# A change to a kernel

A Trainium2 kernel in Tile for eight cores. Each change is traced through the code before it is run; then its result is given, and at the end why.

## The inputs

From the reference program:

~~~python
D_MODEL = 1024
BATCH = 1
SEQ = 2048
DEPTH = 1
DEC_BATCH = 1
DEC_SEQ = 256
PAST_LEN = 128
D_PLE = 256
CHUNK = 64
N_DIR = 2
EPS = 1e-6
GLA_HEADS = 4
GLA_KEY = D_MODEL // 2
GLA_VAL = D_MODEL
GLA_DK = GLA_KEY // GLA_HEADS
GLA_DV = GLA_VAL // GLA_HEADS
GLA_RANK = 16
GLA_TAU = 16.0
SSD_WIDTH = D_MODEL
SSD_HEADDIM = 64
SSD_HEADS = SSD_WIDTH // SSD_HEADDIM
SSD_GROUPS = 4
SSD_HPG = SSD_HEADS // SSD_GROUPS
SSD_STATE = 128
SSD_CONV = 5
SSD_XBC = SSD_WIDTH + 2 * SSD_GROUPS * SSD_STATE
MIX_WIDTH = GLA_VAL + SSD_WIDTH
SPLIT_SIZES = (GLA_KEY, GLA_KEY, GLA_VAL, GLA_VAL, N_DIR * GLA_RANK,
               SSD_WIDTH, SSD_XBC, N_DIR * SSD_HEADS)
IN_WIDTH = (2 * GLA_KEY + 2 * GLA_VAL + N_DIR * GLA_RANK
            + SSD_WIDTH + SSD_XBC + N_DIR * SSD_HEADS)
kernel_name = "hybrid_gla_ssd_parallel_encoder"
_drawn_inputs = setup_float32
def setup_float32(seed: int = 0) -> dict:
    key = jax.random.key(0)
    ks = jax.random.split(key, 24)
    nrm = jax.random.normal
    f32 = jnp.float32
    dt0 = jnp.exp(jax.random.uniform(ks[12], (DEPTH, N_DIR, SSD_HEADS), f32,
                                     float(np.log(1e-3)), float(np.log(1e-1))))
    return {
        "x_prompt": nrm(ks[0], (BATCH, SEQ, D_MODEL), f32),
        "x_sample": nrm(ks[1], (DEC_BATCH, DEC_SEQ, D_MODEL), f32),
        "p_prompt": nrm(ks[2], (DEPTH, BATCH, SEQ, D_PLE), f32),
        "p_sample": nrm(ks[3], (DEPTH, DEC_BATCH, DEC_SEQ, D_PLE), f32),
        "norm_g": 1.0 + 0.02 * nrm(ks[4], (DEPTH, D_MODEL), f32),
        "w_in": nrm(ks[5], (DEPTH, D_MODEL, IN_WIDTH), f32) * D_MODEL ** -0.5,
        "w_gla_gate": nrm(ks[6], (DEPTH, N_DIR, GLA_RANK, GLA_KEY), f32) * GLA_RANK ** -0.5,
        "b_gla_gate": 0.1 * nrm(ks[7], (DEPTH, N_DIR, GLA_KEY), f32),
        "gla_onorm_g": 1.0 + 0.02 * nrm(ks[8], (DEPTH, GLA_DV), f32),
        "conv_w": nrm(ks[9], (DEPTH, SSD_CONV, SSD_XBC), f32) * SSD_CONV ** -0.5,
        "conv_b": 0.02 * nrm(ks[10], (DEPTH, SSD_XBC), f32),
        "dt_bias": dt0 + jnp.log(-jnp.expm1(-dt0)),
        "a_log": jnp.log(jax.random.uniform(ks[11], (DEPTH, N_DIR, SSD_HEADS), f32, 1.0, 16.0)),
        "d_skip": 1.0 + 0.1 * nrm(ks[13], (DEPTH, SSD_HEADS), f32),
        "ssd_norm_g": 1.0 + 0.02 * nrm(ks[14], (DEPTH, SSD_WIDTH), f32),
        "w_out": nrm(ks[15], (DEPTH, MIX_WIDTH, D_MODEL), f32) * MIX_WIDTH ** -0.5,
        "w_ple_gate": nrm(ks[16], (DEPTH, D_MODEL, D_MODEL), f32) * D_MODEL ** -0.5,
        "w_ple_proj": nrm(ks[17], (DEPTH, D_PLE, D_MODEL), f32) * D_PLE ** -0.5,
        "ple_norm_g": 1.0 + 0.02 * nrm(ks[18], (DEPTH, D_MODEL), f32),
        "final_norm_g": 1.0 + 0.02 * nrm(ks[19], (D_MODEL,), f32),
    }
def setup_float32(seed=0):
    import zlib
    import numpy as np
    out = dict(_drawn_inputs(seed))
    spreads = {}
    factors = {'norm_g': 2.942,
     'b_gla_gate': 4.23,
     'gla_onorm_g': 23.759,
     'conv_b': 20.976,
     'ssd_norm_g': 42.888,
     'ple_norm_g': 200.0,
     'final_norm_g': 22.763,
     'd_skip': 63.655}
    for name, (base, spread) in spreads.items():
        noise = np.random.default_rng([zlib.crc32(name.encode()), seed]).standard_normal(out[name].shape)
        drawn = base * np.exp(spread * noise) if base else spread * noise
        out[name] = __import__('jax').numpy.asarray(drawn.astype(out[name].dtype))
    for name, factor in factors.items():
        out[name] = (out[name] * factor).astype(out[name].dtype)
    return out
def setup_inputs():
    return {k: jnp.asarray(v).astype(jnp.bfloat16) for k, v in setup_float32(0).items()}
~~~

## The kernel

This version passes the check below. Parts that the changes do not touch are left out, as marked.

~~~python
import contextlib
import numpy as np
import ml_dtypes
import concourse.bass as bass
from concourse import mybir
from concourse.expressions import smax, smin
from concourse.replica_groups import get_cc_xor_peer_info
BF = mybir.dt.bfloat16
F32 = mybir.dt.float32
AF = mybir.ActivationFunctionType
ALU = mybir.AluOpType
EPS = 1e-6
NT = 288
CH = [(0, 32), (32, 128), (160, 128)]
GROUPS = [list(range(8))]
def input_shard_spec():
    return {}
def _consts():
    i = np.arange(128)
    P, F = i[:, None], i[None, :]
    cols, off, n = [], {}, 0
    def put(name, a):
        nonlocal n
        full = np.zeros((128, a.shape[1]), np.float32)
        full[: a.shape[0]] = a
        off[name] = n
        n += a.shape[1]
        cols.append(full)
    f = lambda c: c.astype(np.float32)
    put("id", np.eye(128))
    put("le", f(P <= F))
    put("ge", f(P >= F))
    put("gt", f(P > F))
    put("lt", f(P < F))
    for T in (32, 128):
        mid = T // 2
        p, q = np.arange(T)[:, None], np.arange(T)[None, :]
        one = np.ones((T, 1))
        s = -1.0 / 16.0
        put("cf%d" % T, s * (f(p <= q) - f(p < mid)))
        put("cb%d" % T, s * (f(p >= q) - f(p >= mid)))
        put("xf%d" % T, s * np.concatenate([f(p < mid), f(p >= mid), one], 1))
        put("xb%d" % T, s * np.concatenate([f(p >= mid), f(p < mid), one], 1))
    put("ind", f((F // 64) == P))
    return np.concatenate(cols, 1).astype(ml_dtypes.bfloat16), off, n
def _sel():
    t = np.zeros((8, 128, 37), np.float32)
    for r in range(8):
        o = 0 if r == 0 else 2
        for i in range(32):
            t[r, i + o, i] = 1.0
        if r > 0:
            t[r, 0, 32] = t[r, 1, 33] = 1.0
        if r < 7:
            t[r, 34, 34] = t[r, 35, 35] = 1.0
            t[r, :, 36] = 1.0
    return t.astype(ml_dtypes.bfloat16)
def _weave(*streams):
    live = [[g, n] for g, n in streams]
    while live:
        for s in list(live):
            for _ in range(s[1]):
                if next(s[0], "end") == "end":
                    live.remove(s)
                    break
def _mix(main, side, n, other=None, every=1):
    i = 0
    while next(main, "end") != "end":
        for _ in range(n):
            next(side, None)
        i += 1
        if other and i % every == 0:
            next(other, None)
class _Ordered:
    def __init__(self, engine, after):
        self.engine, self.after, self.prev, self.on = engine, after, None, False
    def start(self):
        self.on = True
    def _keep(self, i):
        if self.on:
            if self.prev is not None:
                self.after(i, self.prev)
            self.prev = i
        return i
    def matmul(self, *a, **k):
        return self._keep(self.engine.matmul(*a, **k))
    def transpose(self, *a, **k):
        return self._keep(self.engine.transpose(*a, **k))
def kernel(tc, ins, outs):
    nc = tc.nc
    pid = nc.partition_id()
    cnp, co, ncol = _consts()
    cdr = nc.inline_tensor(cnp, name="kconst")
    fdr = nc.inline_tensor(_sel(), name="kflags")
    V, S_, G = nc.vector, nc.scalar, nc.gpsimd
    w_in = ins["w_in"][0].rearrange("(k p) n -> p k n", p=128)
    es = contextlib.ExitStack()
    with es:
        cp = es.enter_context(tc.tile_pool(name="const", bufs=1))
        ap = es.enter_context(tc.tile_pool(name="act", bufs=1))
        pp = es.enter_context(tc.tile_pool(name="ps", bufs=5, space=bass.MemoryType.PSUM))
        tp = es.enter_context(tc.tile_pool(name="tmp", bufs=2))
        wst = es.enter_context(tc.tile_pool(name="wst", bufs=4))
        ss_ = contextlib.ExitStack()
        xp = ss_.enter_context(tc.tile_pool(name="xch", bufs=1))
        stp = ss_.enter_context(tc.tile_pool(name="stp", bufs=4))
        def after(a, b):
            tc.add_manual_dep(a.ins, b.ins.name, mybir.DependencyInfo(mybir.DependencyClass.NoSync, mybir.DependencyReason.DATA))
        PE = _Ordered(nc.tensor, after)
        nb = {"pj": 3, "ps": 3, "py": 2}
        turn = [0]
        def bank(tag):
            if tag is None:
                turn[0] += 1
                return "py" if turn[0] % 5 in (1, 3) and turn[0] < 10000 else "ps"
            return tag
        def psum(tag=None):
            tag = bank(tag)
            return pp.tile([128, 512], F32, name="ps", tag=tag, bufs=nb[tag])
        def psum16(tag=None):
            tag = bank(tag)
            return pp.tile([128, 1024], BF, name="psb", tag=tag, bufs=nb[tag])
        x0 = ap.tile([36, 1024], BF, name="x0")
        x1 = ap.tile([128, 1024], BF, name="x1")
        x2 = ap.tile([128, 1024], BF, name="x2")
        pe_t = ap.tile([128, 768], BF, name="pe_t")
        ps_ = [pe_t[:, c * 256 : c * 256 + 256] for c in range(3)]
        xs = [x0, x1, x2]
        xpr, xsm = ins["x_prompt"][0], ins["x_sample"][0]
        ppr, psm = ins["p_prompt"][0, 0], ins["p_sample"][0, 0]
        base = pid * 288
        mrow = smin(base + 32, 1792)
        S_.preload_act_table_set("softplus")
        cst = cp.tile([128, ncol], BF, name="cst")
        sel = cp.tile([128, 37], BF, name="sel")
        nc.scalar.dma_start(out=cst[:], in_=cdr[:, :])
        nc.gpsimd.dma_start(out=sel[:], in_=fdr[bass.ds(pid, 1), :, :].rearrange("o p c -> (o p) c"))
        with tc.If(pid < 7) as cmp:
            nc.sync.dma_start(out=x1[:], in_=xpr[bass.ds(mrow, 128), :])
            nc.sync.dma_start(out=x2[:], in_=xpr[bass.ds(mrow + 128, 128), :])
            nc.gpsimd.dma_start(out=ps_[1], in_=ppr[bass.ds(mrow, 128), :])
            nc.gpsimd.dma_start(out=ps_[2], in_=ppr[bass.ds(mrow + 128, 128), :])
        with cmp.Else():
            nc.sync.dma_start(out=x1[:], in_=xsm[0:128, :])
            nc.sync.dma_start(out=x2[:], in_=xsm[128:256, :])
            nc.gpsimd.dma_start(out=ps_[1], in_=psm[0:128, :])
            nc.gpsimd.dma_start(out=ps_[2], in_=psm[128:256, :])
        nc.sync.dma_start(out=x0[0:34, :], in_=xpr[bass.ds(smax(base - 2, 0), 34), :])
        nc.sync.dma_start(out=x0[34:36, :], in_=xpr[bass.ds(smin(base + 288, 2046), 2), :])
        def C(name, rows, w, c0=0):
            return cst[0:rows, co[name] + c0 : co[name] + c0 + w]
        mh = cp.tile([128, 4], F32, name="mh")
        G.memset(mh[:], -0.5)
        prm = cp.tile([128, 256], BF, name="prm")
        V.memset(prm[:], 0.0)
        wg = cp.tile([33, 1024], BF, name="wg")
        V.memset(wg[:], 0.0)
        wsm = cp.tile([128, 8, 64], BF, name="wsm")
        r0 = 0
        for nm, n in (("norm_g", 8), ("gla_onorm_g", 2), ("ssd_norm_g", 8), ("ple_norm_g", 8)):
            nc.gpsimd.dma_start(out=prm[r0 : r0 + n, 128:256], in_=ins[nm][0].rearrange("(t p) -> t p", p=128))
            r0 += n
        nc.sync.dma_start(out=wsm[:, :, 0:32], in_=w_in[:, :, 3072:3104])
        nc.sync.dma_start(out=wsm[:, :, 32:64], in_=w_in[:, :, 6176:6208])
        gw, gb = ins["w_gla_gate"][0], ins["b_gla_gate"][0]
        for d in range(2):
            nc.sync.dma_start(out=wg[d * 16 : d * 16 + 16, d * 512 : d * 512 + 512], in_=gw[d])
        nc.sync.dma_start(out=wg[32:33, :], in_=gb.rearrange("d k -> (d k)").unsqueeze(0))
        dtb = cp.tile([128, 32], BF, name="dtb")
        nc.sync.dma_start(out=dtb[:], in_=ins["dt_bias"][0].rearrange("d h -> (d h)").partition_broadcast(128))
        alg = cp.tile([128, 32], BF, name="alg")
        dsk = cp.tile([2, 8], BF, name="dsk")
        gd = cp.tile([128, 8, 128], BF, name="gd")
        def late_params(first):
            q = [
                nc.gpsimd.dma_start(out=alg[:], in_=ins["a_log"][0].rearrange("d h -> (d h)").partition_broadcast(128)),
                nc.gpsimd.dma_start(out=prm[0:80, 0:128], in_=ins["conv_w"][0].rearrange("k (t p) -> (k t) p", p=128)),
                nc.gpsimd.dma_start(out=prm[80:96, 0:128], in_=ins["conv_b"][0].rearrange("(t p) -> t p", p=128)),
                nc.gpsimd.dma_start(out=ps_[0][0:32, :], in_=ppr[bass.ds(base, 32), :]),
                nc.gpsimd.dma_start(out=prm[96:104, 0:128], in_=ins["final_norm_g"][:].rearrange("(t p) -> t p", p=128)),
            ]
            with nc.allow_non_contiguous_dma("16 values"):
                q.append(nc.gpsimd.dma_start(out=dsk[:], in_=ins["d_skip"][0].rearrange("(t h) -> h t", h=2)))
            for i in q:
                after(i, first)
        ones = cp.tile([128, 128], BF, name="ones")
        V.memset(ones[:], 1.0)
        flf = cp.tile([128, 1], F32, name="flf")
        flag = flf[:, 0:1]
        def wload(col, n=512):
            w = wst.tile([128, 8, 512], BF, name="w", tag="w")
            nc.sync.dma_start(out=w[:, :, 0:n], in_=w_in[:, :, col : col + n])
            return w
        wk = wload(512)
        wv = [wload(1024), wload(1536)]
        uT = ap.tile([128, 8, 292], BF, name="uT", tag="uT")
        uTp = ap.tile([128, 8, 296], BF, name="uTp", tag="s1")
        sq3 = cp.tile([128, 3], F32, name="sq3")
        rms = cp.tile([128, 3], F32, name="rms")
        rlo = cp.tile([128, 3], F32, name="rlo")
        rhb = cp.tile([128, 3], BF, name="rhb")
        V.memset(sq3[:], 1024.0)
        for t in (1, 2, 0):
            n = xs[t].shape[0]
            jk = tp.tile([128, 1024], BF, name="jk", tag="t2k", bufs=6)
            S_.activation(out=jk[0:n, :], in_=xs[t][:], func=AF.Square, accum_out=sq3[0:n, t : t + 1])
        V.tensor_scalar(out=rms[:], in0=sq3[:], scalar1=1.0 / 1024, scalar2=EPS, op0=ALU.mult, op1=ALU.add)
        late_params(G.tensor_tensor(out=rms[:], in0=rms[:], in1=mh[:, 0:3], op=ALU.pow))
        V.tensor_copy(rhb[:], rms[:])
        V.tensor_tensor(out=rlo[:], in0=rms[:], in1=rhb[:], op=ALU.subtract)
        dm = []
        for t in (0, 1, 2):
            n = xs[t].shape[0]
            i_ = sel[0:36, 0:36] if t == 0 else C("id", 128, 128)
            pair = []
            for s in (rms, rlo):
                m_ = tp.tile([128, 128], BF, name="dm", tag="m1", bufs=10)
                V.tensor_scalar(out=m_[0:n, 0:n], in0=i_, scalar1=s[0:n, t : t + 1], scalar2=None, op0=ALU.mult)
                pair.append(m_)
            dm.append(pair)
        V.tensor_copy(flf[:], sel[:, 36:37])
        prT = cp.tile([128, 256], F32, name="prT")
        pt = psum16()
        PE.transpose(pt[:, 0:128], prm[:, 128:256], C("id", 128, 128))
        V.tensor_copy(prT[:, 128:256], pt[:, 0:128])
        cwT = lambda k, t: prT[:, k * 16 + t : k * 16 + t + 1]
        cbT = lambda t: prT[:, 80 + t : 81 + t]
        ngT = lambda k: prT[:, 128 + k : 129 + k]
        goT = lambda k: prT[:, 136 + k : 137 + k]
        gsT = lambda k: prT[:, 138 + k : 139 + k]
        gpT = lambda k: prT[:, 146 + k : 147 + k]
        for k in range(8):
            ps = psum()
            kc = slice(k * 128, k * 128 + 128)
            for i in range(2):
                PE.matmul(ps[:, 32:160], lhsT=x1[:, kc], rhs=dm[1][i][:, 0:128], start=(i == 0), stop=(i == 1))
            for i in range(2):
                PE.matmul(ps[:, 160:288], lhsT=x2[:, kc], rhs=dm[2][i][:, 0:128], start=(i == 0), stop=(i == 1))
            for a, b, f in ((0, 32, 0), (288, 292, 32)):
                for i in range(2):
                    PE.matmul(ps[:, a:b], lhsT=x0[0:36, kc], rhs=dm[0][i][0:36, f : f + b - a], start=(i == 0), stop=(i == 1))
            if k % 2 == 0:
                V.tensor_scalar(out=uT[:, k, :], in0=ps[:, 0:292], scalar1=ngT(k), scalar2=None, op0=ALU.mult)
            else:
                S_.activation(out=uT[:, k, :], in_=ps[:, 0:292], func=AF.Copy, scale=ngT(k))
        def rinv(ps, n, name, dep=None):
            r = tp.tile([128, NT], F32, name=name, tag="rinv")
            for i in (
                S_.activation(out=r[:], in_=ps[:, 0:NT], func=AF.Ln, scale=1.0 / n, bias=EPS),
                S_.activation(out=r[:], in_=r[:], func=AF.Exp, scale=-0.5),
            ):
                if dep is not None:
                    after(i, dep)
            return r
        def projT(w, c0, M=128, pad=False):
            ps = psum("pj")
            N = 296 if pad else NT
            for k in range(8):
                rhs = uTp[:, k, :] if pad else uT[:, k, 0:NT]
                PE.matmul(ps[0:M, 0:N], lhsT=w[:, k, c0 : c0 + M], rhs=rhs, start=(k == 0), stop=(k == 7))
            return ps
        lrT = ap.tile([33, NT], BF, name="lrT")
        V.memset(lrT[:], 1.0)
        ps = projT(wsm, 0, M=32)
        V.tensor_copy(lrT[0:32, :], ps[0:32, 0:NT])
        big = ap.tile([128, 8448], BF, name="big", tag="big")
# ... lines 267 to 269 left out
        dt = ap.tile([128, 3, 32], F32, name="dt")
        ab = ap.tile([128, 3, 32], BF, name="ab")
        af = ap.tile([128, 3, 32], F32, name="af")
        Am = cp.tile([128, 32], F32, name="Am")
# ... lines 274 to 294 left out
        qf = ap.tile([128, 2, 4, NT], BF, name="qf", tag="s8")
        kf = ap.tile([128, 2, 4, NT], BF, name="kf", tag="s9")
        ex = ap.tile([128, 2, 4, 9], F32, name="ex")
        tail = ap.tile([128, 3, 32], F32, name="tail")
        dtt = ap.tile([128, 3, 32], F32, name="dtt")
        Ds = ap.tile([128, 3, 32], F32, name="Ds")
        e12 = ap.tile([128, 4096], BF, name="e12", tag="e12")
        Ee = [ap.tile([32, 512], BF, name="E0"), e12[:, 0:2048], e12[:, 2048:4096]]
# ... lines 303 to 330 left out
        def decay_stream():
# ... lines 332 to 344 left out
            for g in range(4):
                for c, (o, T) in enumerate(CH):
                    pe_ = psum()
                    for hh in range(4):
                        h = g * 4 + hh
                        la = tp.tile([128, 128], BF, name="la", tag="m1", bufs=10)
                        lb = tp.tile([128, 128], BF, name="lb", tag="m1", bufs=10)
# ... lines 352 to 359 left out
        for d in range(2):
            abx = []
            for c, (o, T) in enumerate(CH):
                a_ = tp.tile([128, 1024], BF, name="abx", tag="t2k", bufs=6)
# ... lines 364 to 370 left out
        de = ap.tile([128, 4, 8], F32, name="de")
# ... lines 372 to 382 left out
        dT = cp.tile([128, 8], F32, name="dT")
        V.tensor_copy(dT[:], pd[:, 0:8])
        xcT = ap.tile([128, 8, NT], BF, name="xcT")
        BT = ap.tile([128, 4, NT], BF, name="BT")
        CT = ap.tile([128, 4, NT], BF, name="CT")
        sbG = xp.tile([128, 8, 264], BF, name="sbG", tag="sndG")
        sbS = xp.tile([128, 8, 264], BF, name="sbS", tag="sndS")
        dcy = ap.tile([128, 8, 6], F32, name="dcy")
        cg = ap.tile([128, 4, 4], F32, name="cg")
        cs = ap.tile([128, 4, 16], F32, name="cs")
        tt = V.tensor_tensor
        def stt(out, in0, sc, in1, e=V):
            return e.scalar_tensor_tensor(out=out, in0=in0, scalar=sc, in1=in1, op0=ALU.mult, op1=ALU.add)
        v2 = lambda a: a.rearrange("p (a b) -> p a b", a=2)
        def state(nm):
            return stp.tile([128, 2, 1024], BF, name=nm, tag=nm, bufs=1)
        def conv_stream():
            for gi in range(4):
                w = wload(4128 + gi * 512)
                for j in range(4):
                    t = gi * 4 + j
                    dg = tp.tile([128, 5, 128], BF, name="dg", tag="dg", bufs=2)
# ... lines 405 to 408 left out
                    xr = tp.tile([128, 296], BF, name="xr", tag="h5", bufs=7)
# ... lines 410 to 420 left out
        def gla_state_stream():
            for c, (o, T) in enumerate(CH):
                kn = tp.tile([128, 1024], BF, name="kn", tag="t2k", bufs=6)
# ... lines 424 to 463 left out
        def a2a(dst, src):
            with tc.collective(replica_groups=GROUPS, shared_outs=[dst[:]], sems=1) as cc:
                (recv,) = cc.sems
                inc = cc.remote_dma_broadcast_einops(dst[:], src[:], remote_sem=recv, rearrange="R p S f -> S p R f")
                cc.wait_inc(recv, inc, acquire=[dst[:]])
        rbG = xp.tile([128, 8, 264], BF, name="rbG", tag="rcvG")
        a2a(rbG, sbG)
        xf = ap.tile([128, 3, 1024], BF, name="xf", tag="s5")
        xb = ap.tile([128, 3, 1024], BF, name="xb", tag="s6")
        Bn = ap.tile([128, 3, 512], BF, name="Bn", tag="s7")
        H = [state("H%d" % c) for c in range(3)]
        VWs = H[1]
        def b64(a):
            return a.unsqueeze(2).to_broadcast([a.shape[0], a.shape[1], 64])
        def h64(a):
            return a.rearrange("p (h e) -> p h e", e=64)
        s8 = lambda a: a.rearrange("p (s f) -> p s f", s=8)
        def sscale(out, in0, dec, in1, e):
            t = tp.tile([128, 1024], BF, name="sst", tag="t2k", bufs=6)
            e.tensor_tensor(out=h64(t[:]), in0=h64(in0), in1=b64(dec), op=ALU.mult)
            if len(out.shape) == 3:
                e.tensor_tensor(out=out, in0=s8(t[:]), in1=s8(in1), op=ALU.add)
            else:
                e.tensor_tensor(out=out, in0=t[:], in1=in1, op=ALU.add)
        def ssd_state_stream():
            for c, (o, T) in enumerate(CH):
# ... lines 490 to 492 left out
                xn = tp.tile([128, 1024], BF, name="xn", tag="t2k", bufs=6)
                S_.copy(out=xn[0:T, :], in_=pt[0:T, :])
                xt = [tp.tile([128, 1024], BF, name="xt%d" % d, tag="t2k", bufs=6) for d in range(2)]
# ... lines 496 to 527 left out
        zg = ap.tile([128, 8, NT], BF, name="zg", tag="s2")
        zs = ap.tile([128, 8, NT], BF, name="zs", tag="s3")
        def q_stream():
            w = wload(0)
            for h in range(4):
                ps = projT(w, h * 128)
                for d in range(2):
                    V.scalar_tensor_tensor(out=qf[:, d, h, :], in0=ps[:, 0:NT], scalar=128.0 ** -0.5, in1=qf[:, d, h, :], op0=ALU.mult, op1=ALU.mult)
                yield
        silus = []
        def z_stream():
            for j, (col, zt) in enumerate(((2048, zg), (2560, zg), (3104, zs), (3616, zs))):
                w = wload(col)
                for i in range(4):
                    ps = projT(w, i * 128)
                    silus.append(S_.activation(out=zt[:, (j % 2) * 4 + i, :], in_=ps[:, 0:NT], func=AF.Silu))
                    yield
        def glaG():
            rbf = ap.tile([128, 8, 2], F32, name="rbfG")
            tt(out=rbf[:], in0=rbG[:, :, 256:258], in1=rbG[:, :, 258:260], op=ALU.add)
            ob = xp.tile([128, 8, 256], BF, name="obG", tag="sndG")
            V.memset(ob[:, 0, 0:128], 0.0)
            V.memset(ob[:, 7, 128:256], 0.0)
            for st in range(7):
                for r, q, a, i in ((st, st + 1, 0, 0), (7 - st, 6 - st, 128, 1)):
                    stt(ob[:, q, a : a + 128], ob[:, r, a : a + 128], rbf[:, r, i : i + 1], rbG[:, r, a : a + 128])
            rb2 = xp.tile([128, 8, 256], BF, name="rb2G", tag="rcvG")
            a2a(rb2, ob)
            return rb2
        zst = z_stream()
        _weave((q_stream(), 1), (ssd_state_stream(), 1))
        rb2G = glaG()
        rbS = xp.tile([128, 8, 264], BF, name="rbS", tag="rcvS")
        a2a(rbS, sbS)
        yi = xcT
        dD = [tp.tile([128, 4, 128], BF, name="dD%d" % i, tag="dg", bufs=2) for i in range(2)]
        for t in range(8):
            S_.activation(out=dD[t // 4][:, t % 4, :], in_=C("id", 128, 128), func=AF.Copy, scale=dT[:, t : t + 1])
        def ssd_local_stream():
            pys = {}
            def scores(g, c):
# ... lines 569 to 571 left out
                cbf = tp.tile([128, 128], BF, name="cbf", tag="m1", bufs=10)
                cbb = tp.tile([128, 128], BF, name="cbb", tag="m1", bufs=10)
                first = tt(out=cbf[0:T, 0:T], in0=ps[0:T, 0:T], in1=C("le", T, T), op=ALU.mult)
                follow(first)
                tt(out=cbb[0:T, 0:T], in0=ps[0:T, 0:T], in1=C("gt", T, T), op=ALU.mult)
                Tm = []
                r4 = lambda a: a.rearrange("p (h i) -> p h i", h=4)
                for d, cbx in ((0, cbf), (1, cbb)):
                    t_ = tp.tile([128, 512], BF, name="T%d" % d, tag="T%d" % d)
                    V.tensor_tensor(out=r4(t_[0:T, 0 : 4 * T]), in0=r4(Ee[c][:, g * 4 * T : (g + 1) * 4 * T]), in1=cbx[0:T, 0:T].unsqueeze(1).to_broadcast([T, 4, T]), op=ALU.mult)
                    Tm.append(t_)
                def back():
                    if c == 0:
                        pys[g] = [psum("py"), psum("py")]
                        for j in range(2):
                            PE.matmul(pys[g][j][:, 0:NT], lhsT=dD[g // 2][:, (2 * g + j) % 4, :], rhs=xcT[:, 2 * g + j, :], start=True, stop=False)
                    for hh in range(4):
                        h = g * 4 + hh
                        dst = pys[g][hh // 2][(hh % 2) * 64 : (hh % 2) * 64 + 64, o : o + T]
                        for d, xd in ((0, xf), (1, xb)):
                            PE.matmul(dst, lhsT=xd[0:T, c, h * 64 : h * 64 + 64], rhs=Tm[d][0:T, hh * T : hh * T + T], start=False, stop=False)
                return back
            def between(g, j):
                t = 2 * g + j
                tc_ = slice(t * 128, t * 128 + 128)
                ps = psum("ps")
                pr = psum("ps")
                for pq, Hx, c in ((ps, H[0][:, 0, tc_], 1), (ps, VWs[:, 0, tc_], 2), (pr, VWs[:, 1, tc_], 0), (pr, H[2][:, 1, tc_], 1)):
                    o, T = CH[c]
                    PE.matmul(pq[:, o : o + T], lhsT=Hx, rhs=CT[:, g, o : o + T], start=True, stop=True)
                parts = []
                for pq, d, a, b in ((ps, 0, 32, 288), (pr, 1, 0, 160)):
                    t_ = tp.tile([128, NT], BF, name="zt", tag="h5", bufs=7)
                    tt(out=t_[:, a:b], in0=pq[:, a:b], in1=ed[d][:, t, a:b], op=ALU.mult)
                    parts.append((d, t_, a, b))
                def back():
                    py = pys[g][j]
                    for d, t_, a, b in parts:
                        PE.matmul(py[:, a:b], lhsT=C("id", 128, 128), rhs=t_[:, a:b], start=False, stop=(d == 1))
                    S_.copy(out=yi[:, t, :], in_=py[:, 0:NT])
                    for d, c, i in ((0, 1, 0), (0, 2, 1), (1, 1, 2), (1, 0, 3)):
                        o, T = CH[c]
                        if d == 0:
                            S_.activation(out=ed[d][:, t, o : o + T], in_=ed[d][:, t, o : o + T], func=AF.Copy, scale=de[:, i, t : t + 1])
                        else:
                            G.tensor_scalar(out=ed[d][:, t, o : o + T], in0=ed[d][:, t, o : o + T], scalar1=de[:, i, t : t + 1], scalar2=None, op0=ALU.mult)
                return back
            back = None
            for g in range(4):
                for front in [lambda c=c: scores(g, c) for c in range(3)] + [lambda j=j: between(g, j) for j in range(2)]:
                    nxt = front()
                    if back:
                        back()
                    back = nxt
                    yield
            back()
            yield
        at = ap.tile([128, 3, 512], BF, name="at", tag="s7")
        qc = ap.tile([128, 2, 4, NT], BF, name="qc", tag="s1")
        def gla_att_stream():
            for c, (o, T) in enumerate(CH):
                pa, pb = psum(), psum()
                for h in range(4):
                    for d, pq in ((0, pa), (1, pb)):
                        PE.matmul(pq[0:T, h * T : h * T + T], lhsT=kf[:, d, h, o : o + T], rhs=qf[:, d, h, o : o + T], start=True, stop=True)
                S_.copy(out=at[0:T, c, 0 : 4 * T], in_=pa[0:T, 0 : 4 * T])
                r3 = lambda a: a.rearrange("p (h i) -> p h i", h=4)
                V.copy_predicated(
                    out=r3(at[0:T, c, 0 : 4 * T]),
                    mask=C("gt", T, T).bitcast(mybir.dt.uint16).unsqueeze(1).to_broadcast([T, 4, T]),
                    data=r3(pb[0:T, 0 : 4 * T]),
                )
                for d in range(2):
                    for h in range(4):
                        V.tensor_scalar(out=qf[:, d, h, o : o + T], in0=qf[:, d, h, o : o + T], scalar1=ex[:, d, h, 3 * c : 3 * c + 1], scalar2=None, op0=ALU.mult)
                        sc = ((None, Dg(0, 0, h), cg[:, 0, h : h + 1]), (cg[:, 2, h : h + 1], Dg(2, 1, h), None))[d][c]
                        if sc is None:
                            S_.copy(out=qc[:, d, h, o : o + T], in_=qf[:, d, h, o : o + T])
                        else:
                            S_.activation(out=qc[:, d, h, o : o + T], in_=qf[:, d, h, o : o + T], func=AF.Copy, scale=sc)
                yield
        gate, passed = [], []
        def follow(i):
            if gate:
                after(i, gate[min(len(passed), len(gate) - 1)])
                passed.append(i)
        def ssdG():
            rbf = ap.tile([128, 8, 4], F32, name="rbfS")
            tt(out=rbf[:], in0=rbS[:, :, 256:260], in1=rbS[:, :, 260:264], op=ALU.add)
            ob = xp.tile([128, 8, 256], BF, name="obS", tag="sndS")
            V.memset(ob[:, 0, 0:128], 0.0)
            V.memset(ob[:, 7, 128:256], 0.0)
            for st in range(7):
                r, q = 7 - st, 6 - st
                t_ = tp.tile([128, 128], BF, name="pm", tag="pm")
                G.tensor_tensor(out=t_[:, 0:64], in0=ob[:, r, 192:256], in1=rbf[:, r, 3:4].to_broadcast([128, 64]), op=ALU.mult)
                G.tensor_tensor(out=ob[:, q, 192:256], in0=t_[:, 0:64], in1=rbS[:, r, 192:256], op=ALU.add)
                for j in range(2):
                    b = 64 * j
                    stt(ob[:, st + 1, b : b + 64], ob[:, st, b : b + 64], rbf[:, st, j : j + 1], rbS[:, st, b : b + 64])
                gate.append(stt(ob[:, q, 128:192], ob[:, r, 128:192], rbf[:, r, 2:3], rbS[:, r, 128:192]))
            rb2 = xp.tile([128, 8, 256], BF, name="rb2S", tag="rcvS")
            a2a(rb2, ob)
            return rb2
        def gla_out_stream():
            def finish(h, po, sqs, tag):
                pn = psum(tag)
                for b in range(2):
                    PE.matmul(pn[:, 0:NT], lhsT=ones[:], rhs=sqs[b][:], start=(b == 0), stop=(b == 1))
                rr = rinv(pn, 256, "ro", lnexp)
                for b in range(2):
                    z_ = zg[:, 2 * h + b, :]
                    follow(V.scalar_tensor_tensor(out=z_, in0=po[b][:, 0:NT], scalar=goT(b), in1=z_, op0=ALU.mult, op1=ALU.mult))
                for b in range(2):
                    z_ = zg[:, 2 * h + b, :]
                    tt(out=z_, in0=z_, in1=rr[:], op=ALU.mult)
            for h in range(4):
                tag = "pj"
                po = [psum(tag), psum(tag)]
                for b in range(2):
                    vc = slice(h * 256 + b * 128, h * 256 + b * 128 + 128)
                    local = ([(VWg[:, 1, vc], 1)], [(St[0][:, 0, vc], 0), (St[2][:, 1, vc], 1)], [(VWg[:, 0, vc], 0)])
                    for c, (o, T) in enumerate(CH):
                        dst = po[b][:, o : o + T]
                        PE.matmul(dst, lhsT=v[0:T, c, vc], rhs=at[0:T, c, h * T : h * T + T], start=(c == 0), stop=False)
                        for st_, d in local[c]:
                            PE.matmul(dst, lhsT=st_, rhs=qf[:, d, h, o : o + T], start=False, stop=False)
                sqs = []
                for b in range(2):
                    for d in range(2):
                        PE.matmul(po[b][:, 0:NT], lhsT=rb2G[:, 2 * h + b, d * 128 : d * 128 + 128], rhs=qc[:, d, h, :], start=False, stop=(d == 1))
                    sq = tp.tile([128, NT], BF, name="sq", tag="h5", bufs=7)
                    S_.activation(out=sq[:], in_=po[b][:, 0:NT], func=AF.Square)
                    sqs.append(sq)
                yield
                finish(h, po, sqs, tag)
                yield
        def ple_stream():
            wpp = ap.tile([128, 2, 1024], BF, name="wpp", tag="s9")
            nc.sync.dma_start(out=wpp[:], in_=ins["w_ple_proj"][0].rearrange("(k p) n -> p k n", p=128))
            pT = tp.tile([128, 1024], BF, name="pT", tag="t2k", bufs=6)
            pt = psum16("pj")
            for k in range(2):
                for c, (o, T) in enumerate(CH):
                    PE.transpose(pt[:, k * NT + o : k * NT + o + T], ps_[c][0:T, k * 128 : k * 128 + 128], C("id", T, T))
            V.tensor_copy(pT[:, 0 : 2 * NT], pt[:, 0 : 2 * NT])
            yield
            esq = ap.tile([128, 8, NT], BF, name="esq", tag="uT")
            for m in range(8):
                ps = psum("pj")
                for k in range(2):
                    PE.matmul(ps[:, 0:NT], lhsT=wpp[:, k, m * 128 : m * 128 + 128], rhs=pT[:, k * NT : k * NT + NT], start=(k == 0), stop=(k == 1))
                S_.activation(out=en[:, m, :], in_=ps[:, 0:NT], func=AF.Copy, scale=gpT(m))
                S_.activation(out=esq[:, m, :], in_=ps[:, 0:NT], func=AF.Square)
                if m % 2:
                    yield
            pnn = psum("pj")
            for m in range(8):
                PE.matmul(pnn[:, 0:NT], lhsT=ones[:], rhs=esq[:, m, :], start=(m == 0), stop=(m == 7))
            rr = rinv(pnn, 1024, "re", lnexp)
            for m in range(8):
                G.tensor_tensor(out=en[:, m, :], in0=en[:, m, :], in1=rr[:], op=ALU.mult)
            yield
        wov = ins["w_out"][0].rearrange("(k p) n -> p k n", p=128)
        wgv = ins["w_ple_gate"][0].rearrange("(k p) n -> p k n", p=128)
        wo = []
        hp = ap.tile([128, 8, NT], F32, name="hp", tag="s5")
        def wo_load():
            for m in range(4):
                w = wst.tile([128, 16, 256], BF, name="wo", tag="w")
                nc.sync.dma_start(out=w[:], in_=wov[:, :, m * 256 : m * 256 + 256])
                wo.append(w)
        def o_stream():
            for m in range(8):
                mc = slice(m * 128, m * 128 + 128)
                oc = slice((m % 2) * 128, (m % 2) * 128 + 128)
                ps = psum("pj")
                for k in range(8):
                    PE.matmul(ps[:, 0:NT], lhsT=wo[m // 2][:, k, oc], rhs=zg[:, k, :], start=(k == 0), stop=False)
                for c, (o, T) in enumerate(CH):
                    n = xs[c].shape[0]
                    rs = sel[0:36, 0:32] if c == 0 else C("id", 128, 128)
                    PE.matmul(ps[:, o : o + T], lhsT=xs[c][0:n, mc], rhs=rs, start=False, stop=(c == 2))
                S_.copy(out=hp[:, m, :], in_=ps[:, 0:NT])
                yield
        turn[0] = 10000
        en = ap.tile([128, 8, NT], BF, name="en")
        loc = ssd_local_stream()
        att = gla_att_stream()
        for _ in att:
            next(zst)
            next(zst)
        PE.start()
        for _ in range(2):
            next(zst)
        for _ in range(2):
            next(zst)
            next(loc)
        rb2S = ssdG()
        _mix(zst, loc, 1)
        lnexp = S_.preload_act_table_set("natural_log_exp_and_others")
        for i in silus:
            after(lnexp, i)
        wo_load()
        ost = o_stream()
        wpl = ple_stream()
        _mix(gla_out_stream(), loc, 1, wpl, 2)
        def ssd_out_stream():
            for t in range(8):
                g = t // 2
                for d in range(2):
                    ps = psum(("ps", "pj")[d])
                    PE.matmul(ps[:, 0:NT], lhsT=rb2S[:, t, d * 128 : d * 128 + 128], rhs=CT[:, g, :], start=True, stop=True)
                    t_ = tp.tile([128, NT], BF, name="zt", tag="h5", bufs=7)
                    tt(out=t_[:], in0=ps[:, 0:NT], in1=ed[d][:, t, :], op=ALU.mult)
                    tt(out=yi[:, t, :], in0=t_[:], in1=yi[:, t, :], op=ALU.add)
                tt(out=yi[:, t, :], in0=yi[:, t, :], in1=zs[:, t, :], op=ALU.mult)
                S_.activation(out=zs[:, t, :], in_=yi[:, t, :], func=AF.Copy, scale=gsT(t))
                S_.activation(out=yi[:, t, :], in_=yi[:, t, :], func=AF.Square)
                yield
        wpg = [ap.tile([128, 8, 512], BF, name="wpg%d" % m, tag=("s6", "e12")[m]) for m in range(2)]
        for m in range(2):
            nc.sync.dma_start(out=wpg[m][:], in_=wgv[:, :, m * 512 : m * 512 + 512])
        _weave((loc, 1), (ost, 1), (wpl, 1), (ssd_out_stream(), 1))
        turn[0] = 0
        ss_.close()
        outp = es.enter_context(tc.tile_pool(name="outp", bufs=1))
        hT = ap.tile([128, 8, NT], BF, name="hT", tag="uT")
        hf = ap.tile([128, 8, NT], BF, name="hf", tag="s9")
        o0, o1 = outs[0][0], outs[1][0]
        ala, alb = [outp.tile([128, 8, 1024], BF, name="al%d" % i) for i in range(2)]
        alc = ap.tile([128, 8, 1024], BF, name="alc", tag="big")
        NG = 8
        pieces = ((0, 104, ala), (104, 104, alb), (208, 80, alc))
        areas = [al[0:T] for _, T, al in pieces]
        cc = es.enter_context(tc.collective(replica_groups=GROUPS, shared_outs=areas, sems=NG * len(areas)))
        def y_step(i, m, ks=range(8)):
            o, T, al = pieces[i]
            oc_ = slice(o, o + T)
            oc = slice((m % 2) * 128, (m % 2) * 128 + 128)
            if ks[0] == 0:
                bank_of["y", i, m] = psum("ps")
            ps = bank_of["y", i, m]
            for k in ks:
                PE.matmul(ps[:, 0:T], lhsT=wo[m // 2][:, k + 8, oc], rhs=zs[:, k, oc_], start=(k == 0), stop=(k == 7))
            if ks[-1] != 7:
                return
            yr = outp.tile([128, 192], F32, name="yr", tag="yr", bufs=4)
            tt(out=yr[:, 0:T], in0=ps[:, 0:T], in1=rry[:, oc_], op=ALU.mult)
            (V if i or m % 2 else G).tensor_tensor(out=hT[:, m, oc_], in0=yr[:, 0:T], in1=hp[:, m, oc_], op=ALU.add)
        def gate_step(i, m):
            o, T, al = pieces[i]
            oc_ = slice(o, o + T)
            oc = slice((m % 4) * 128, (m % 4) * 128 + 128)
            ps = psum("pj")
            for k in range(8):
                PE.matmul(ps[:, 0:T], lhsT=wpg[m // 4][:, k, oc], rhs=hT[:, k, oc_], start=(k == 0), stop=(k == 7))
            sg = tp.tile([128, NT], BF, name="sg", tag="h5", bufs=7)
            S_.activation(out=sg[:, 0:T], in_=ps[:, 0:T], func=AF.Sigmoid)
            tt(out=sg[:, 0:T], in0=sg[:, 0:T], in1=en[:, m, oc_], op=ALU.mult)
            tt(out=hf[:, m, oc_], in0=sg[:, 0:T], in1=hT[:, m, oc_], op=ALU.add)
            S_.activation(out=sq8[:, m, 0:T], in_=hf[:, m, oc_], func=AF.Square)
        def turn_step(i, m):
            o, T, al = pieces[i]
            if m == 0:
                bank_of["t", i] = [psum("py"), psum("py"), psum("ps")]
            pa, pb, pq = bank_of["t", i]
            pt = pa if m < 4 else pb
            PE.matmul(pt[0:T, (m % 4) * 128 : (m % 4) * 128 + 128], lhsT=hf[:, m, o : o + T], rhs=gd[:, m, :], start=True, stop=True)
            PE.matmul(pq[0:T, 0:1], lhsT=sq8[:, m, 0:T], rhs=ones[:, 0:1], start=(m == 0), stop=(m == 7))
            if m == 7:
                send_part(i, (pa, pb), pq[:, 0:1], o, T, al)
        bank_of = {}
        sq8 = outp.tile([128, 8, 192], BF, name="sq8")
        def send_part(q, pt, pq, o, T, al):
            sf = tp.tile([128, 2], F32, name="sf", tag="sf")
            V.tensor_scalar(out=sf[0:T, 1:2], in0=pq[0:T, :], scalar1=1.0 / 1024, scalar2=EPS, op0=ALU.mult, op1=ALU.add)
            G.tensor_tensor(out=sf[0:T, 0:1], in0=sf[0:T, 1:2], in1=mh[0:T, 0:1], op=ALU.pow)
            my = tp.tile([128, 1024], BF, name="my", tag="t2k", bufs=6)
            S_.activation(out=my[0:T, 0:512], in_=pt[0][0:T, :], func=AF.Copy, scale=sf[0:T, 0:1])
            V.tensor_scalar(out=my[0:T, 512:1024], in0=pt[1][0:T, :], scalar1=sf[0:T, 0:1], scalar2=None, op0=ALU.mult)
            for arm in tc.SwitchCoreId([mybir.EngineType.Pool, mybir.EngineType.SP], n=128):
                rank = arm.logical % 8
                peers = [get_cc_xor_peer_info(arm.logical - rank + r, r, node_id_4=arm.node_id_4) for r in range(8)]
                to = peers[rank]
                if rank:
                    cc.remote_dma(al[0:T, rank, :], my[0:T, :], remote_sem=cc.sems[q * NG + rank], dma_engine_mask=to.peer_dma_mask, pid=to.peer_pid, routing_id=to.peer_routing_id)
                    continue
                if q == 0:
                    cc.wait_entry_barrier(synchronizes=[])
                nc.sync.dma_start(out=o0[o : o + T, :], in_=my[0:T, :])
                for g in (1, 7, 4, 5, 6, 2, 3):
                    a, b = g, g + 1
                    cc.wait_inc(cc.sems[q * NG + g], sum(bin(p.peer_dma_mask).count("1") for p in peers[a:b]), acquire=[al[0:T, a:b]])
                    if g < 7:
                        nc.sync.dma_start(out=o0[g * 288 + o : g * 288 + o + T, :], in_=al[0:T, g, :])
                        continue
                    n = max(0, min(32 - o, T))
                    if n:
                        nc.sync.dma_start(out=o0[2016 + o : 2016 + o + n, :], in_=al[0:n, 7, :])
                    if n < T:
                        nc.sync.dma_start(out=o1[o + n - 32 : o + T - 32, :], in_=al[n:T, 7, :])
        pn = psum("py")
        for t in range(8):
            if t == 7:
                for m in range(3):
                    y_step(0, m, range(7))
            PE.matmul(pn[:, 0:NT], lhsT=ones[:], rhs=yi[:, t, :], start=(t == 0), stop=(t == 7))
        rry = rinv(pn, 1024, "ry", lnexp)
        for m in range(3):
            y_step(0, m, (7,))
        for m in range(3, 8):
            y_step(0, m)
        late = []
        for i in range(3):
            if i < 2:
                for m in range(3):
                    y_step(i + 1, m)
            for m in range(8):
                gate_step(i, m)
                late.append(m)
                if m >= 3:
                    turn_step(i, late.pop(0))
            for m in range(3, 8 if i < 2 else 0):
                y_step(i + 1, m)
                if late:
                    turn_step(i, late.pop(0))
            while late:
                turn_step(i, late.pop(0))
~~~

## The check

Each version is built for the chip and then run in the instruction-level simulator with its race detector on. The run must end, and the outputs must be finite and agree with the reference within bounds. A version can fail by a data race, a semaphore race, a deadlock, NaN or inf, wrong values, a read of memory that it has not written, or a refusal by the build. The simulator fills memory that was never written with NaN and refuses most reads of bytes that still belong to an earlier tile. Tile gives a tile its slot at its first write; tiles of one tag take their slots in the order in which the code first writes them, while other ready work may be reordered; a deadlock over slots is found when the kernel is built.

## Change 1, to the kernel above

~~~diff
--- before.py
+++ after.py
@@ -768,6 +768,8 @@
             next(zst)
             next(loc)
         rb2S = ssdG()
+        for _ in range(4):
+            next(zst)
         _mix(zst, loc, 1)
         lnexp = S_.preload_act_table_set("natural_log_exp_and_others")
         for i in silus:
~~~

### Trace

1. The diff has one hunk. Four extra `next(zst)` calls are placed after `rb2S = ssdG()` and before `_mix(zst, loc, 1)`. No shape, tag or semaphore is edited. What moves is the code order of `z_stream` (tag "pj", `w`, `zg`/`zs`) and, through `_mix`, how far `loc` gets before each later section.

2. Count of `zst`. It yields 4 × 4 = 16 times. The `att` loop has three trips with two calls each, which gives 6. Two more, then two more paired with `next(loc)`, give 10, with `loc` at 2. Previously `_mix(zst, loc, 1)` met 6 more yields, so `loc` reached 8. Now it starts at 14, meets 2 yields, and `loc` reaches 4.

3. Count through `_mix(gla_out_stream(), loc, 1, wpl, 2)`. `gla_out_stream` yields twice for each of four heads, 8 in all. `loc` goes from 4 to 12 (16 before). `wpl` gets 4 steps. The final `_weave` therefore starts at `loc` step 13 instead of 17.

4. Where each `loc` front and back falls. Fronts run 5 per `g`: three `scores`, then two `between`. Step n runs front n-1 and then the back of front n-2. For g=3 the `scores` fronts are indices 15, 16, 17, so their backs fall in steps 17, 18, 19. The backs of `between(3, 0)` and `between(3, 1)` fall in steps 20 and 21.

5. Do the weight loads or activation tables change? The `wload` calls keep their order, and `wo_load()` still follows the last of them. `lnexp` is still placed after every entry of `silus`. `follow` attaches to `gate` entries that `ssdG` has already issued. Nothing here makes a cycle.

6. Is the late `wpg` write a hazard? `wpg[1]` takes tag "e12" and `wpg[0]` takes "s6", while later `scores` still read `Ee[c]` and `xb`. The first write waits for the old tile's accessors, and in the passing order fronts 16 and 17 also came after these DMAs. No PE work before `gate_step` reads `wpg`, so these loads can simply wait.

7. The same question for `hp`. It has tag "s5" in the `bufs=1` pool, the slot of `xf`. `o_stream` writes it with `S_.copy(out=hp[:, m, :], in_=ps[:, 0:NT])`, where `ps` is a "pj" bank. That copy cannot start until `xf` is released. The last `xf` reads are `lhsT=xd[0:T, c, ...]` in the back of `scores(3, 2)`, step 19. Until then each `ost` step keeps one of `"pj": 3`.

8. Passing order as calibration. Round 1 is step 17, with `ost` 0 holding one bank. Round 2 is step 18, with `ost` 1 holding a second. The third bank serves `wpl` and `ssd_out_stream`, and is freed by their ACT and DVE readers. Round 3 begins with step 19, which issues the last `xf` reads before `ost` 2 needs a bank. So it closes with one bank to spare.

9. New order. Round 1: step 13, `ost` 0 holds one; `wpl` m=6, 7 and `ssd_out` t=0 pass through the others. Round 2: step 14, `ost` 1 holds a second; `pnn` and `ssd_out` t=1 use the third. Round 3: step 15, `ost` 2 holds the third; `wpl` has ended; `ssd_out` t=2 with d=1 asks `psum("pj")` and no bank is free. Step 19 is only in round 7.

10. Can PE go past that matmul? `PE.start()` was called earlier, and `_keep` runs `self.after(i, self.prev)` on every later matmul, chaining them in code order. The t=2 matmul waits for a "pj" bank; the banks wait for the `hp` copies; those wait for the release of `xf`; `xf` waits for matmuls of steps 17 to 19, which the chain puts behind the t=2 matmul. The circle is closed, and no engine timing opens it. The left-out lines of `scores` only shape its fronts; the `xf` reads are printed.

11. Remaining place: `yi`. Round 7 runs step 19 and then `ssd_out` t=6, but `S_.copy(out=yi[:, t, :], ...)` for t=6 comes in step 20. `ssd_out` 6 would read unreplaced `xcT` and unscaled `ed`, and its squares would then be overwritten. In round 8, t=7 precedes step 21 likewise. For t=0 to 5 the backs (steps 5, 6, 10, 11, 15, 16) come early enough. Run to the end, this would give wrong values.

12. Weighing. Two faults follow from `loc` lagging by four steps: the slot circle over "pj" and "s5", certain on every schedule and met when slots are assigned at build time, and the misordered `yi`, visible only in a completed run. The first is met first, so a deadlock reported while building is the forecast.

Verdict before the run: it deadlocks (chance of passing: 3 in 100).

### Result

The version deadlocked.

~~~text
concourse.bass_interp.DeadlockException: Deadlock detected!
Tile wpg1_2501 (needed by I-2503, InstDMACopy from kernel.py::796) is waiting for a slot of tag 'e12' of pool 'act' (bufs=1); all of that tag's slots are held by e12_379.
Tile wpg0_2500 (needed by I-2502, InstDMACopy from kernel.py::796) is waiting for a slot of tag 's6' of pool 'act' (bufs=1); all of that tag's slots are held by xb_1560.
Tile hp_1791 (needed by I-2534, InstTensorCopy from kernel.py::755) is waiting for a slot of tag 's5' of pool 'act' (bufs=1); all of that tag's slots are held by xf_1559.
Tile ps_2657 (needed by I-2658, InstMatmult from kernel.py::86) is waiting for a slot of tag 'pj' of pool 'ps' (bufs=3); all of that tag's slots are held by ps_2522, ps_2576, ps_2639.
If the tiles on a line above must be live at the same time, raise bufs= for their tag or give some of them another tag.
Core 0, ins I-2660, InstTensorTensor from kernel.py::788 deadlocked waiting for instruction I-2658, InstMatmult from kernel.py::86 to complete in instruction I-2660
Core 0, ins I-2661, InstTensorTensor from kernel.py::789 deadlocked waiting for instruction I-2660, InstTensorTensor from kernel.py::788 to complete in instruction I-2661
Core 0, ins I-2662, InstTensorTensor from kernel.py::790 deadlocked waiting for instruction I-2661, InstTensorTensor from kernel.py::789 to complete in instruction I-2662
Core 0, ins I-2663, InstActivation from kernel.py::791 deadlocked waiting for instruction I-2662, InstTensorTensor from kernel.py::790 to complete in instruction I-2663
Core 0, ins I-2664, InstActivation from kernel.py::792 deadlocked waiting for instruction I-2663, InstActivation from kernel.py::791 to complete in instruction I-2664
Core 0, ins I-2664, InstActivation from kernel.py::792 deadlocked waiting for instruction I-2662, InstTensorTensor from kernel.py::790 to complete in instruction I-2664
[cut]
~~~

## Trying a fix

Steps 7, 9 and 10 found this: hp_1791 waits for xf_1559 in 's5', and ps_2657 is the t=2 "pj" matmul, shut out by ps_2522, ps_2576 and ps_2639. The message is cut. A repair must bring `loc` back to step 8, which also mends step 11's `yi` order.

~~~diff
--- before.py
+++ after.py
@@ -771,5 +771,5 @@
         for _ in range(4):
             next(zst)
-        _mix(zst, loc, 1)
+        _mix(zst, loc, 3)
         lnexp = S_.preload_act_table_set("natural_log_exp_and_others")
         for i in silus:
~~~

The four early `zst` steps stay. The two left now carry three `loc` steps each, so `loc` goes from 2 to 8, then to 16, and `_weave` starts at step 17 as in the passing version. Step 19 then precedes the third `ost` bank, and every `yi` back precedes its `ssd_out` step. The new risk is three `loc` steps in a row, but `z_stream` takes only "pj" and `loc` the other banks, so it weighs little. Chance of passing: 94 in 100.

The patched version passed the check.

The run confirms that restoring the step count cures the fault; the patched version was not run on a chip. The try's "must bring `loc` back to step 8" is too strict: `loc` may catch up later, as long as step 19 comes ahead of the bank request that cannot be met and each `yi` back ahead of its `ssd_out` step. The patch adds no ordering rule. It gives up the one-to-one mix, with three `loc` steps per remaining `zst` step, and keeps the early calls. Four `next(loc)` calls after `_mix` should serve too, untested. That `loc` takes only "the other banks" guesses at the tag in left-out lines of `scores`.

## Why change 1 failed

The rule comes from the message and the code: a "pj" bank is reused only after its readers run, and a reader that writes `hp` first waits for the last use of `xf` in tag "s5". Those uses must therefore stand in the matmul chain ahead of the request that finds no bank. The kernel before the change was protected by step count alone: step 19 came in round 3, ahead of `ost` 2.

On a chip. The build stops while the instructions are being ordered, so no program exists and nothing reaches a chip.

The trace in hindsight. The forecast was right. Steps 9 and 10 decided it: three banks held by `ost` and the t=2 matmul blocked, with `_keep` closing the circle. The message fits: ps_2522 is followed by 11 matmuls before I-2534, which is what `ost` 0 issues, eight over `k` and three over `CH`.

The failing run shows that the `hp` wait is part of a deadlock. The patched version leaves the `wpg` DMAs in their place and passes, so their waits are harmless once `loc` is far enough on.

The `yi` misorder of step 11 recounts correctly (t=6 is read in round 7, its back runs in step 20, round 8) but was never run to the end. The patched version does not have it, since `_weave` starts at `loc` step 17: steps 20 and 21 fall in rounds 4 and 5.

To carry over. When a change consumes yields of one woven generator early, recount how far its partners get before the next weave. Then, for each new tile that takes over a tag whose slots are all held, check that the last use of the tile it replaces is not chained behind a bank request that can be met only after the new tile gets its slot.
